# A change to a kernel

A Trainium2 kernel in raw Bass. Each change is traced through the code before it is run; then its result is given, and at the end why.

## The inputs

From the reference program:

~~~python
D_MODEL = 1024
BATCH = 1
SEQ = 2048
DEPTH = 1
CHUNK = 64
EPS = 1e-6
GLA_HEADS = 4
GLA_DK = D_MODEL // 2 // GLA_HEADS
GLA_DV = D_MODEL // GLA_HEADS
GLA_RANK = 16
GLA_TAU = 16.0
SWA_HD = 64
SWA_HEADS = D_MODEL // SWA_HD
SWA_KV_HEADS = max(SWA_HEADS // 8, 1)
WINDOW = 128
WINDOW_CHUNKS = max(WINDOW // CHUNK, 1)
ROPE_THETA = 10000.0
GLA_QK = GLA_HEADS * GLA_DK
GLA_V = GLA_HEADS * GLA_DV
SWA_Q = SWA_HEADS * SWA_HD
SWA_KV = SWA_KV_HEADS * SWA_HD
SPLITS = (GLA_QK, GLA_QK, GLA_V, GLA_RANK, GLA_V, SWA_Q, SWA_KV, SWA_KV, SWA_Q, D_MODEL, D_MODEL)
D_IN = GLA_QK + GLA_QK + GLA_V + GLA_RANK + GLA_V + SWA_Q + SWA_KV + SWA_KV + SWA_Q + D_MODEL + D_MODEL
kernel_name = "hybrid_gla_swa_sink_gated_merge"
_drawn_inputs = setup_inputs
def setup_inputs(seed: int = 0) -> dict:
    key = jax.random.key(seed)
    ks = jax.random.split(key, 16)
    f32 = jnp.float32
    x = jax.random.normal(ks[0], (BATCH, SEQ, D_MODEL), f32)
    offset = jax.random.randint(ks[1], (BATCH, 1), 0, 4096, dtype=jnp.int32)
    positions = (offset + jnp.arange(SEQ, dtype=jnp.int32)[None, :]).astype(jnp.int32)
    g_pre = 1.0 + 0.02 * jax.random.normal(ks[2], (DEPTH, D_MODEL), f32)
    w_in = jax.random.normal(ks[3], (DEPTH, D_MODEL, D_IN), f32) * D_MODEL ** -0.5
    w_decay_up = jax.random.normal(ks[4], (DEPTH, GLA_RANK, GLA_QK), f32) * GLA_RANK ** -0.5
    b_decay_up = 0.1 * jax.random.normal(ks[5], (DEPTH, GLA_QK), f32)
    g_gla = 1.0 + 0.02 * jax.random.normal(ks[6], (DEPTH, GLA_HEADS, GLA_DV), f32)
    attn_sinks = 0.5 * jax.random.normal(ks[7], (DEPTH, SWA_HEADS), f32)
    w_branch_gla = jax.random.normal(ks[8], (DEPTH, GLA_V, D_MODEL), f32) * GLA_V ** -0.5
    w_branch_swa = jax.random.normal(ks[9], (DEPTH, SWA_Q, D_MODEL), f32) * SWA_Q ** -0.5
    b_merge = 0.02 * jax.random.normal(ks[10], (DEPTH, 2 * D_MODEL), f32)
    w_out = jax.random.normal(ks[11], (DEPTH, D_MODEL, D_MODEL), f32) * D_MODEL ** -0.5
    g_post = 1.0 + 0.02 * jax.random.normal(ks[12], (DEPTH, D_MODEL), f32)
    return {"x": x, "positions": positions, "g_pre": g_pre, "w_in": w_in,
            "w_decay_up": w_decay_up, "b_decay_up": b_decay_up, "g_gla": g_gla,
            "attn_sinks": attn_sinks, "w_branch_gla": w_branch_gla, "w_branch_swa": w_branch_swa,
            "b_merge": b_merge, "w_out": w_out, "g_post": g_post}
def setup_inputs(seed=0):
    import zlib
    import numpy as np
    out = dict(_drawn_inputs(seed))
    spreads = {}
    factors = {'g_gla': 3.944, 'attn_sinks': 8.0, 'b_merge': 8.0, 'g_post': 4.081}
    for name, (base, spread) in spreads.items():
        noise = np.random.default_rng([zlib.crc32(name.encode()), seed]).standard_normal(out[name].shape)
        drawn = base * np.exp(spread * noise) if base else spread * noise
        out[name] = __import__('jax').numpy.asarray(drawn.astype(out[name].dtype))
    for name, factor in factors.items():
        out[name] = (out[name] * factor).astype(out[name].dtype)
    return out
~~~

## The kernel

This version passes the check below. Parts that the changes do not touch are left out, as marked.

~~~python
import numpy as np
import concourse.bass as bass
from concourse import mybir
from contextlib import ExitStack
from collections import namedtuple
P = 128
D = 1024
SEQ = 2048
SB = 1024
NSB = SEQ // SB
HT = SB // 2
NT = SB // P
KH = 4
HEADS_A, DK, DV = 4, 128, 256
CH = 64
HD = 64
RANK = 16
TAU = 16.0
EPS = 1e-6
NEG = -1e30
NEWTON = 3
K1 = 1024
ORDER = ([("v", 0), ("kvB", 0), ("qB", 0), ("qB", 1), ("zB", 0), ("zB", 1), ("qB", 2), ("qB", 3), ("zB", 2),
          ("zB", 3)]
         + [("qk", 0), ("qk", 1), ("v", 1), ("zA", 0), ("zA", 1),
            ("qk", 2), ("qk", 3), ("v", 2), ("v", 3), ("zA", 2), ("zA", 3)]
         + [("mA", j) for j in range(4)] + [("mB", j) for j in range(4)]
         + [("yA", j) for j in range(4)] + [("yB", j) for j in range(4)]
         + [("out", j) for j in range(4)])
NGS = len(ORDER)
NH = 29
Group = namedtuple("Group", "n sb kind idx fast at size")
GROUPS = []
for _sb in range(NSB):
    for _n, (_kind, _idx) in enumerate(ORDER):
        _fast = _n < NH and not (_sb == 0 and _n == 0)
        _at = GROUPS[-1].at + GROUPS[-1].size if GROUPS else 0
        GROUPS.append(Group(len(GROUPS), _sb, _kind, _idx, _fast, _at, 7 if _fast else 8))
NG = len(GROUPS)
NS = GROUPS[-1].at + GROUPS[-1].size
SLOT = [(g, i) for g in GROUPS for i in range(g.size)]
BASE = [GROUPS[sb * NGS].at for sb in range(NSB)]
YBASE = [GROUPS[sb * NGS + NH].at for sb in range(NSB)]
def at(s):
    return SLOT[s] if 0 <= s < NS else (None, -1)
def step(s, r):
    g, i = at(s - r) if s >= r else (None, -1)
    return g if i == 0 else None
FAST = [g.n for g in GROUPS if g.fast]
ROPED = ("kvB", "qB")
STORED = [g.n for g in GROUPS if g.kind not in ("yB",) and not (g.kind == "out" and g.sb == NSB - 1)]
FINISHED = [g.n for g in GROUPS if g.fast and g.kind not in ("qk", "v")]
ROPES = [g.n for g in GROUPS if g.kind in ROPED]
def upto(groups, n):
    return sum(1 for m in groups if m < n)
def group_no(sb, kind, idx):
    return sb * NGS + ORDER.index((kind, idx))
FAST_ORDER = ("B11", "T2", "T1", "T3", "B21", "T4", "B22")
FAST_TOKENS = ("A11", "S2", "S1", "S3", "A12", "A22", "S4")
PLAIN_ORDER = ("B11", "B21", "B12", "B22")
FIRST_ORDER = ("B11", "B12", "B21", "B22")
QUARTER = {"B11": 0, "B12": 1, "B21": 2, "B22": 3}
Operand = namedtuple("Operand", "n g name start end")
OPERANDS = []
OPERAND_NO = {}
for _g in GROUPS:
    for _j, _name in enumerate(FAST_ORDER if _g.fast else PLAIN_ORDER if _g.n else FIRST_ORDER):
        OPERAND_NO[_g.n, _name] = len(OPERANDS)
        OPERANDS.append(Operand(len(OPERANDS), _g, _name, _g.at + _j, _g.at + _j + (0 if _g.fast else 4)))
NWB = 7
HI_AHEAD, LO_AHEAD = 5, 4
HI_AT = {}
LO_AT = {}
for _o in OPERANDS:
    HI_AT[_o.start - HI_AHEAD] = _o
    LO_AT[_o.start - LO_AHEAD] = _o
H_SLOT = [dict(A11=0, S2=1, S1=2, S3=3, A12=4, A22=5, S4=6, A21=3)]
GA_SLOT, GB_SLOT, Y_SLOT = [], [], []
for _sb in range(NSB):
    _h = H_SLOT[_sb]
    GA_SLOT.append(dict(A11=_h["A11"], A12=_h["S2"], A21=_h["S1"], A22=_h["S3"]))
    GB_SLOT.append(dict(A11=_h["A12"], A12=_h["A22"], A21=_h["S4"], A22=_h["A11"]))
    Y_SLOT.append(dict(A11=_h["S2"], A12=_h["S1"], A21=_h["S3"], A22=7))
    H_SLOT.append(dict(A11=_h["A22"], S2=_h["S4"], S1=_h["A11"], S3=_h["S2"], A12=_h["S1"], A22=_h["S3"],
                       S4=_h["A12"]))
QUARTERS = ("A11", "A12", "A21", "A22")
Fill = namedtuple("Fill", "n sb what name place load split free")
FILLS = []
def fill(sb, what, name, place, load, split, free):
    FILLS.append(Fill(len(FILLS), sb, what, name, place, load, split, free))
for _name in ("A11", "A12", "A21", "A22", "S1", "S2", "S4", "S3"):
    fill(0, "h", _name, H_SLOT[0][_name], -1, dict(S1=2, S2=4, S4=5, S3=7).get(_name, -1),
         5 if _name == "S3" else -1)
for _sb in range(NSB):
    _e = YBASE[_sb]
    for _name, _load, _split, _free in (("A11", -10, -6, -7), ("A12", -9, -5, -6), ("A21", 1, 2, -5),
                                        ("A22", 2, 3, -4)):
        fill(_sb, "ga", _name, GA_SLOT[_sb][_name], _e + _load, _e + _split, _e + _free)
    for _name, _load, _split, _free in (("A11", 8, 11, -3), ("A12", 11, 14, -2), ("A21", 14, 17, -1),
                                        ("A22", 17, 27, 26)):
        fill(_sb, "gb", _name, GB_SLOT[_sb][_name], _e + _load, _e + _split, _e + _free)
    if _sb + 1 < NSB:
        for _name, _load, _split, _free in (("A11", 60, 64, 59), ("S2", 61, 66, 62), ("S1", 68, 70, 63),
                                            ("S4", 70, 74, 58), ("S3", 76, 91, 90), ("A12", 78, 92, 91),
                                            ("A22", 93, 95, 94)):
            fill(_sb + 1, "h", _name, H_SLOT[_sb + 1][_name], _e + _load, _e + _split, _e + _free)
FILL_NO = {(f.sb, f.what, f.name): f.n for f in FILLS}
NHEAD = 8
SPLIT_AT = {f.split: f for f in FILLS if f.split >= 0}
TABLES = 9
BLOB = 6
LR = (18, 19)
DECAY = {26 + 8 * t // 3: t for t in range(NT)}
VT_AT = GROUPS[1].at
SWA = {55 + 5 * n: n for n in range(16)}
GLA = {138 + 15 * n // 4: n for n in range(16)}
SUMS = 2
SQUARES = {64 + 2 * t: t for t in range(NT)}
RSTD = 80
RB = {88: 0, 93: 1}
HPREP = {97 + 22 * j: j for j in range(KH)}
NORM = {97 + 6 * x: x for x in range(16)}
GATE_BUFS = 2
NORM_BUFS = 3
def col_sums_on_vector(g):
    return 1 <= g.n % NGS <= 9
def rel(s):
    sb = 1 if s >= BASE[1] else 0
    return sb, s - BASE[sb]
def two_pi_parts(n):
    rest, parts = 2 * np.pi, []
    for _ in range(n - 1):
        unit = 2.0 ** (np.floor(np.log2(abs(rest))) - 6)
        part = float(np.round(rest / unit) * unit)
        parts.append(part)
        rest -= part
    return parts + [float(np.float32(rest))]
COLS = dict(gpre=8, ggla=8, bmerge=16, gpost=8, inv_freq=1, half_pi=1, one=1, ind=2, ones=2, sinks=16)
NCOLS = sum(COLS.values())
LRW0 = 512
LATER0 = LRW0 + 12 * 6 * RANK
NBLOB = LATER0 + P
NBLOB_OUT = 9
class Block:
    def __init__(self, nc, start):
        self.nc, self.top = nc, start
    def take(self, nbytes):
        start = self.top
        self.top = start + (nbytes + 31) // 32 * 32
        return start
    def tile(self, name, shape, dt, start=None):
        nbytes = 4 * int(np.prod(shape[1:]))
        return self.nc.alloc_sbuf_tensor_at(name, list(shape), dt,
                                            offset=self.take(nbytes) if start is None else start)
def build(nc, x, xq, w, wd, wlr, pos, cols, mats, out):
    f32, f32r, i32 = mybir.dt.float32, mybir.dt.float32r, mybir.dt.int32
    ALU, ACT, AX = mybir.AluOpType, mybir.ActivationFunctionType, mybir.AxisListType
    def spill(name, shape, dt=f32):
        return nc.dram_tensor(name, list(shape), dt, kind="Internal").ap()
    qb_d = spill("qb_d", [16 * HD, SEQ])
    kb_d = spill("kb_d", [2 * HD, CH + SEQ])
    vb_d = spill("vb_d", [CH + SEQ, 2 * HD])
    zb_d = spill("zb_d", [D, SEQ])
    qa_d = spill("qa_d", [HEADS_A * DK, SEQ])
    ka_d = spill("ka_d", [HEADS_A * DK, SEQ])
    va_d = spill("va_d", [D, SEQ])
    za_d = spill("za_d", [D, SEQ])
    ma_d = spill("ma_d", [D, SEQ])
    mb_d = spill("mb_d", [D, SEQ])
    ya_d = spill("ya_d", [D, SEQ])
    ga_d = spill("ga_d", [D, SEQ])
    gb_d = spill("gb_d", [D, SEQ])
    raw_d = spill("raw_d", [D, SB])
    dw_d = spill("dw_d", [SEQ, HEADS_A * DK])
    h_d = {name: spill(f"h_{name}", [P, KH, HT]) for name in FAST_TOKENS}
    tab_d = spill("tab_d", [2, HD // 2, SEQ])
    blob_d = spill("blob_d", [P, NBLOB])
    with ExitStack() as ctx:
        mem = Block(nc, (nc.sbuf_base + 31) // 32 * 32)
        tile = mem.tile
        a_hi, a_lo, a_at = [], [], []
        for n in range(7):
            start = mem.take(16 * K1)
            a_at.append(start)
            a_hi.append(tile(f"a_hi{n}", [P, KH, HT], f32r, start))
            a_lo.append(tile(f"a_lo{n}", [P, KH, HT], f32r, start + 8 * K1))
        w_hi = [tile(f"w_hi{n}", [P, KH, P], f32r) for n in range(NWB)]
        w_lo = [tile(f"w_lo{n}", [P, KH, P], f32r) for n in range(NWB)]
        w_raw = [tile(f"w_raw{n}", [P, 4, KH * P], f32) for n in range(2)]
        t_at = [mem.take(2 * K1) for _ in range(3)]
        t3, t1, t2 = (tile(f"t_{n}", [P, KH * P], f32, t_at[k]) for k, n in enumerate("312"))
        ct_at = [mem.take(2 * K1) for _ in range(4)]
        ct = [tile(f"ct{n}", [P, HT], f32, ct_at[n]) for n in range(4)]
        u2_at = mem.take(2 * K1)
        u2 = tile("u2", [P, HT], f32, u2_at)
        tmp_at = [mem.take(2 * K1) for _ in range(2)]
        tmp = [tile(f"tmp{n}", [P, HT], f32, tmp_at[n]) for n in range(2)]
        m = mem.take(22 * K1 + 512)
        stage_at = mem.take(18 * K1)
        xs = tile("xs", [P, 4, KH, HT], f32, m)
        s1_raw = tile("s1_raw", [P, KH, HT], f32, m + 32 * K1)
        sq = [tile(f"sq{n}", [P, 2, HT], f32, a_at[6] + 4 * K1 * n) for n in range(2)]
        pos_i = tile("pos_i", [P, HT], i32, u2_at)
        r_abs = tile("r_abs", [P, HT], f32, u2_at)
        wd_raw = tile("wd_raw", [P, 512], f32, ct_at[0])
        wd_hi = tile("wd_hi", [P, 512], f32r, ct_at[1])
        wd_lo = tile("wd_lo", [P, 512], f32r, ct_at[2])
        lr_raw = tile("lr_raw", [P, 12, RANK], f32, ct_at[3])
        lr_w = tile("lr_w", [P, 12, 2 * RANK], f32r, t_at[2])
        later_raw = tile("later_raw", [P, P], f32, t_at[0])
        later_f = tile("later_f", [P, P], f32r, t_at[0] + 512)
        zeros = tile("zeros", [P, P], f32, a_at[6] + 8 * K1)
        blob = tile("blob", [P, NBLOB], f32r, m)
        lrk = tile("lrk", [P, SB], f32r, m + 8 * K1)
        d_at = (m + 16 * K1, stage_at + 8 * K1)
        soft = [tile(f"soft{n}", [P, 512], f32, d_at[n]) for n in range(2)]
        la_lo = [tile(f"la_lo{n}", [P, 512], f32r, d_at[n]) for n in range(2)]
        log_a = [tile(f"log_a{n}", [P, 512], f32, d_at[n] + 2 * K1) for n in range(2)]
        la_hi = [tile(f"la_hi{n}", [P, 512], f32r, d_at[n] + 4 * K1) for n in range(2)]
        q_s = [tile(f"q_s{n}", [P, 4, P], f32, m + 2 * K1 * n) for n in range(2)]
        kw_s = [tile(f"kw_s{n}", [P, CH + P], f32, m + 4 * K1 + 768 * n) for n in range(2)]
        v_s = [tile(f"v_s{n}", [P, 2, HD], f32, m + 5 * K1 + 512 + 512 * n) for n in range(2)]
        z_s = tile("z_s", [P, 4, P], f32, m + 6 * K1 + 512)
        prob = [tile(f"prob{n}", [P, 8, P], f32, m + 8 * K1 + 512 + 4 * K1 * n) for n in range(2)]
        prob_t = tile("prob_t", [P, 8, P], f32, m + 16 * K1 + 512)
        gb = tile("gb", [P, 4, P], f32, m + 20 * K1 + 512)
        q_g = [tile(f"q_g{n}", [P, 2, P], f32, m + 5 * K1 * n) for n in range(2)]
        k_g = [tile(f"k_g{n}", [P, 2, P], f32, m + 5 * K1 * n + K1) for n in range(2)]
        v_g = [tile(f"v_g{n}", [P, 4, P], f32, m + 5 * K1 * n + 2 * K1) for n in range(2)]
        d_g = [tile(f"d_g{n}", [P, 2 * P], f32, m + 5 * K1 * n + 4 * K1) for n in range(2)]
        z_g = tile("z_g", [P, 4, P], f32, m + 10 * K1)
        kd = tile("kd", [P, 2 * DK], f32, m + 12 * K1)
        vt = tile("vt", [P, 2 * DV], f32, m + 13 * K1)
        s_mid = tile("s_mid", [P, 2, DV], f32, m + 15 * K1)
        o_n = tile("o_n", [P, 4, P], f32, m + 17 * K1)
        ga = tile("ga", [P, 4, P], f32, m + 19 * K1)
        a_at.append(m)
        a_hi.append(tile("a_hi7", [P, KH, HT], f32r, m))
        a_lo.append(tile("a_lo7", [P, KH, HT], f32r, m + 8 * K1))
        gate = [[tile(f"gate{b}{n}", [P, HT], f32, m + (0, 16 * K1)[k] + 2 * K1 * n) for n in range(2)]
                for k, b in enumerate("ab")]
        ya = [tile("ya0", [P, HT], f32, m + 20 * K1), tile("ya1", [P, HT], f32, stage_at + 16 * K1)]
        acc = [tile(f"acc{n}", [P, HT], f32, m + 16 * K1 + 2 * K1 * n) for n in range(2)]
        tab = tile("tab", [P, 2, SB], f32, stage_at)
        v_tm = tile("v_tm", [P, 4, P], f32, stage_at + 16 * K1)
        rb = tile("rb", [P, 2, HT], f32, stage_at)
        x_tok = [tile(f"x_tok{n}", [P, D], f32, stage_at + 4 * K1 + 4 * K1 * n) for n in range(2)]
        hx = [tile(f"hx{n}", [P, HT], f32, stage_at + 4 * K1 + 2 * K1 * n) for n in range(7)]
        n_raw = [tile(f"n_raw{n}", [P, HT], f32, stage_at + 4 * K1 + 2 * K1 * n) for n in range(NORM_BUFS)]
        n_x = [tile(f"n_x{n}", [P, HT], f32, stage_at + 10 * K1 + 2 * K1 * n) for n in range(NORM_BUFS)]
        fill_in = [tile(f"fill_in{n}", [P, KH, HT], f32, stage_at + 8 * K1 * n) for n in range(2)]
        end = H_SLOT[NSB - 1]
        keep = [tile(f"keep{n}", [P, 8, HT], f32, a_at[end[q]]) for n, q in enumerate(("A11", "A22"))]
        x_end = [tile("x_end0", [P, 8, HT], f32, a_at[end["S4"]]), tile("x_end1", [P, 8, HT], f32, stage_at)]
        state = tile("state", [P, HEADS_A, DV], f32)
        mat_s = tile("mat_s", [P, P], f32)
        col_s = tile("col_s", [P, NCOLS], f32)
        gate_g = tile("gate_g", [P, 8], f32)
        half_b = tile("half_b", [P, 16], f32)
        nsink = tile("nsink", [P, 16], f32)
        decay_s = tile("decay_s", [P, HEADS_A, NT, 2], f32)
        r_sm = tile("r_sm", [P, 10, NT], f32)
        tp = tile("tp", [P, 8], f32)
        ntop = [tile(f"ntop{n}", [P, 8], f32) for n in range(2)]
        sd = tile("sd", [P, 8], f32)
        se = tile("se", [P, 8], f32)
        den = [tile(f"den{n}", [P, 8], f32) for n in range(2)]
        g_sm = [tile(f"g_sm{n}", [P, 10, 2], f32) for n in range(2)]
        cs, c0 = {}, 0
        for name, width in COLS.items():
            cs[name] = col_s[:, c0:c0 + width]
            c0 += width
        ident = mat_s
        pu = [ctx.enter_context(nc.psum_tensor(f"pu{b}", [P, HT], f32)) for b in range(3)]
        pm = [ctx.enter_context(nc.psum_tensor(f"pm{b}", [P, HT], f32)) for b in range(5)]
        def sem(name):
            return ctx.enter_context(nc.semaphore(name))
        const_in, pos_in, prep_in, tab_in, blob_in = (sem(n) for n in ("const_in", "pos_in", "prep_in", "tab_in",
                                                                       "blob_in"))
        xs_in = [sem(f"xs_in{q}") for q in range(4)]
        raw_in = [sem(f"raw_in{n}") for n in range(2)]
        fill_ok = [sem(f"fill_in_ok{n}") for n in range(2)]
        ct_out = [sem(f"ct_out{n}") for n in range(4)]
        blob_out, tab_out, pad_out, vtm_out, gb_out, ga_out, h_out = (
            sem(n) for n in ("blob_out", "tab_out", "pad_out", "vtm_out", "gb_out", "ga_out", "h_out"))
        dw_out = [sem(f"dw_out{n}") for n in range(2)]
        swa_in = [sem(f"swa_in{n}") for n in range(2)]
        swa_z_in = sem("swa_z_in")
        gla_in = [sem(f"gla_in{n}") for n in range(2)]
        gla_z_in = sem("gla_z_in")
        gate_in = [sem(f"gate_in{n}") for n in range(2)]
        ya_in = [sem(f"ya_in{n}") for n in range(2)]
        xt_in = [sem(f"xt_in{n}") for n in range(2)]
        hx_in = sem("hx_in")
        norm_in = [sem(f"norm_in{n}") for n in range(NORM_BUFS)]
        norm_out = [sem(f"norm_out{n}") for n in range(NORM_BUFS)]
        x_end_in = [sem(f"x_end_in{n}") for n in range(2)]
        end_out = sem("end_out")
        prod_ok, lr_ok, lg_ok, sf_ok, vtr_ok, sc_ok, pt_ok, pv_ok, tr_ok, up_ok, rd_ok, ot_ok, sum_ok, rb_ok = (
            sem(n) for n in ("prod_ok", "lr_ok", "lg_ok", "sf_ok", "vtr_ok", "sc_ok", "pt_ok", "pv_ok", "tr_ok",
                             "up_ok", "rd_ok", "ot_ok", "sum_ok", "rb_ok"))
        w_hi_ok, p1_ok, tanh_ok, a_hi_ok, y_hi_ok, sq_head_ok, prep_a_ok, sin_ok, lrk_hi_ok, act_seq = (
            sem(n) for n in ("w_hi_ok", "p1_ok", "tanh_ok", "a_hi_ok", "y_hi_ok", "sq_head_ok", "prep_a_ok",
                             "sin_ok", "lrk_hi_ok", "act_seq"))
        cos_ok = sem("cos_ok")
        soft_ok, la_hi_ok, dw_ok, vtm_ok, exp_ok, pt_a_ok, vt_ok, o_sq_ok, o_n_ok, out_ok, rb_sb_ok, x_sq_ok = (
            sem(n) for n in ("soft_ok", "la_hi_ok", "dw_ok", "vtm_ok", "exp_ok", "pt_a_ok", "vt_ok", "o_sq_ok",
                             "o_n_ok", "out_ok", "rb_sb_ok", "x_sq_ok"))
        c_ok = [sem(f"c_ok{n}") for n in range(4)]
        f_ok = [sem(f"f_ok{n}") for n in range(4)]
        plain_ok = sem("plain_ok")
        u2_ok, u4_ok, t3_ok, t1_ok, t2_ok, t4_ok, a_lo_d_ok, dve_seq, prep_d_ok, trig_ok, rstd_ok = (
            sem(n) for n in ("u2_ok", "u4_ok", "t3_ok", "t1_ok", "t2_ok", "t4_ok", "a_lo_d_ok", "dve_seq",
                             "prep_d_ok", "trig_ok", "rstd_ok"))
        h_ok, s_ok, lrk_lo_ok, log_ok, la_lo_ok, ntop_ok, p_ok, pt_d_ok, gb_ok = (
            sem(n) for n in ("h_ok", "s_ok", "lrk_lo_ok", "log_ok", "la_lo_ok", "ntop_ok", "p_ok", "pt_d_ok", "gb_ok"))
        kd_ok, st_ok, o_r_ok, ga_ok, ya_ok, yb_ok, y_ok, hx_ok, n_stt_ok = (
            sem(n) for n in ("kd_ok", "st_ok", "o_r_ok", "ga_ok", "ya_ok", "yb_ok", "y_ok", "hx_ok", "n_stt_ok"))
        w_lo_ok, a_lo_p_ok, y_lo_ok, acc_ok, n_add_ok, zero_ok, ones_ok, e_add_ok = (
            sem(n) for n in ("w_lo_ok", "a_lo_p_ok", "y_lo_ok", "acc_ok", "n_add_ok", "zero_ok", "ones_ok",
                             "e_add_ok"))
        def as_f32(ap):
            return ap.bitcast(f32)
        def flat(ap):
            return ap.rearrange("p a b -> p (a b)")
        def fast_no(g):
            return upto(FAST, g.n)
        def ct_free(eng, g, n):
            eng.wait_ge(ct_out[n], 16 * upto(STORED, g.n))
            if (g.kind == "yB" and g.idx) or (g.kind == "out" and g.idx == 0):
                eng.wait_ge(y_lo_ok, 16 * g.sb + 4 * ((g.idx or 4) - 1) + n + 1)
        def col_sum_waits(eng, g, name):
            n = fast_no(g)
            if name == "T4":
                eng.wait_ge(w_lo_ok, OPERAND_NO[g.n, "T2"] + 1)
                eng.wait_ge(t2_ok, n + 1)
            elif n:
                eng.wait_ge(w_lo_ok, OPERAND_NO[FAST[n - 1], "T4" if name == "T2" else name] + 1)
            if name == "T3":
                eng.wait_ge(raw_in[g.n % 2], 16 * (g.n // 2 + 1))
            elif name == "T2":
                eng.wait_ge(t3_ok, n + 1)
        def col_sum(tt, g, name):
            raw = w_raw[g.n % 2]
            if name == "T3":
                tt(t3[:, :], raw[:, 3, :], raw[:, 1, :], ALU.subtract).then_inc(t3_ok, 1)
            elif name == "T1":
                tt(t1[:, :], raw[:, 1, :], raw[:, 0, :], ALU.subtract).then_inc(t1_ok, 1)
            elif name == "T2":
                tt(t2[:, :], t3[:, :], raw[:, 0, :], ALU.add).then_inc(t2_ok, 1)
            else:
                tt(t2[:, :], raw[:, 2, :], t2[:, :], ALU.subtract).then_inc(t4_ok, 1)
        def tile_done(eng, g, n):
            if g.kind == "yA":
                eng.wait_ge(ya_ok, 16 * g.sb + 4 * g.idx + n + 1)
            elif g.kind == "out":
                eng.wait_ge(out_ok, 16 * g.sb + 4 * g.idx + n + 1)
            elif not g.fast:
                eng.wait_ge(plain_ok, n + 1)
            elif g.kind in ("qk", "v") or (n == 0 and g.kind not in ROPED):
                eng.wait_ge(c_ok[n], fast_no(g) + 1)
            else:
                eng.wait_ge(f_ok[n], upto(FINISHED if n else ROPES, g.n) + 1)
        def bank_of(g, i):
            if g.fast:
                return (0, 1, 2, 1, 0, 1, 2)[i]
            return plain_no(g, i // 2 if g.n else 2 * (i // 4) + i % 2) % 3
        def plain_no(g, c):
            return c if g.n == 0 else (g.n % NGS - NH) * 4 + c
        HEAD_PART = dict(A11=(xs[:, 0, :, :], h_ok, 4), A12=(xs[:, 1, :, :], h_ok, 8),
                         A21=(xs[:, 2, :, :], h_ok, 12), A22=(xs[:, 3, :, :], h_ok, 16),
# ... lines 372 to 375 left out
        def _(sp):
            def go(dst, src, done):
                sp.dma_start(dst, src).then_inc(done, 16)
            def load_w(n):
                go(w_raw[n % 2][:, :, :], w[n % NGS], raw_in[n % 2])
            def load_fill(f):
                before = f.n - 2
# ... lines 383 to 385 left out
                if f.what == "h":
                    if f.name == "A11":
                        sp.wait_ge(h_out, 16 * 7 * KH)
                    go(fill_in[k][:, :, :], h_d[f.name], fill_ok[k])
                    return
                if f.what == "ga":
                    if f.name == "A11":
# ... lines 393 to 425 left out
            def stored(n):
                for c in ct_out:
                    sp.wait_ge(c, 16 * upto(STORED, n + 1))
# ... lines 429 to 449 left out
            def load_swa_z(sb, job):
                n = 16 * sb + job
                g, t = divmod(job, NT)
                t0 = sb * SB + t * P
                if t == 0:
                    stored(group_no(sb, "zB", 2 * g + 1))
                sp.wait_ge(gb_ok, n)
                go(z_s[:, :, :], zb_d[g * 512:(g + 1) * 512, t0:t0 + P].rearrange("(e p) t -> p e t", p=P), swa_z_in)
# ... lines 458 to 477 left out
            def load_gla_z(sb, job):
                n = 16 * sb + job
                pr, t = divmod(job, NT)
                t0 = sb * SB + t * P
                sp.wait_ge(ga_ok, n)
                go(z_g[:, :, :], za_d[pr * 512:(pr + 1) * 512, t0:t0 + P].rearrange("(e p) t -> p e t", p=P), gla_z_in)
            def branch_tile(sb, c):
                j, n = divmod(c, 4)
                e = 2 * j + n % 2
                t0 = sb * SB + (n // 2) * HT
                return slice(e * P, (e + 1) * P), slice(t0, t0 + HT)
            def load_gate(sb, c):
                b = c % 2
# ... lines 491 to 672 left out
        def _(pe):
            tr = nc.tensor.transpose
            def mm(dst, weights, moving, start=True, stop=True, again=False):
                if again:
                    return nc.tensor.matmul(dst, weights, moving, start=start, stop=stop, skip_group_check=True)
                return nc.tensor.matmul(dst, weights, moving, start=start, stop=stop)
            def fill_ready(sb, what, name):
                n = FILL_NO[sb, what, name]
                pe.wait_ge(a_lo_d_ok, n + 1)
                pe.wait_ge(a_lo_p_ok, n + 1)
            def bank_wait(g, i):
                n = fast_no(g)
                if g.fast:
# ... lines 686 to 699 left out
                    if g.n == 1 and i < 3:
                        pe.wait_ge(plain_ok, (4, 2, 3)[i])
                    if g.n % NGS == 0 and i < 3:
                        pe.wait_ge(out_ok, 16 * g.sb - 2 + i)
                elif g.n == 0:
# ... lines 705 to 716 left out
            def product(s):
# ... lines 718 to 731 left out
                if g.kind in ("yA", "yB"):
                    if g.idx == 0:
                        fill_ready(g.sb, "ga" if g.kind == "yA" else "gb", name)
                elif g.kind != "out" and (g.n % NGS == 0 or (g.n == 1 and name[0] == "S")):
                    fill_ready(g.sb, "h", name)
                bank_wait(g, i)
# ... lines 738 to 764 left out
            def decay_logits(n):
                t = n % NT
                pe.wait_ge(lrk_lo_ok, 2 * (n // NT) + 1 + t // 4)
                pe.wait_ge(ones_ok, n // NT + 1)
                if t < 2:
                    pe.wait_ge(lrk_lo_ok, 2 * (n // NT) + t + 1)
                else:
                    pe.wait_ge(dw_ok, n - 1)
                mm(pm[t % 2][:, :], lrk[0:98, t * P:(t + 1) * P], blob[0:98, 0:512]).then_inc(lg_ok, 1)
            def decay_sums(n):
                pe.wait_ge(la_lo_ok, n + 1)
                pe.wait_ge(dw_ok, n)
                b = n % 2
                for k, part in enumerate((la_hi, la_lo)):
                    mm(pm[4][:, :], blob[:, LATER0:NBLOB], part[b][:, :], start=k == 0, stop=k == 1)
                for h in range(HEADS_A):
                    ins = mm(pm[b][:, 2 * h:2 * h + 2], log_a[b][:, h * DK:(h + 1) * DK], cs["ind"])
                ins.then_inc(sf_ok, 1)
            def value_transposes(sb, half):
                g = GROUPS[sb * NGS + 1]
                for n in (2 * half, 2 * half + 1):
                    pe.wait_ge(c_ok[n], fast_no(g) + 1)
                if half == 0:
                    pe.wait_ge(vtm_ok, 2 * sb + 1)
                for n in range(2):
                    for t in range(4):
                        ins = tr(pm[4][:, t * P + n * HD:t * P + (n + 1) * HD],
                                 ct[2 * half + n][HD:P, t * P:(t + 1) * P], ident[HD:P, HD:P])
                ins.then_inc(vtr_ok, 1)
            def scores(n):
                b = n % 2
                pe.wait_ge(swa_in[b], (n // 2 + 1) * 16 * 5)
                pe.wait_ge(exp_ok, n)
                for e in range(4):
                    for par in range(2):
                        dims = slice(par * HD, (par + 1) * HD)
                        for c in range(2):
                            rows = slice(c * CH, (c + 1) * CH)
                            ins = mm(pm[par][rows, e * P:(e + 1) * P], q_s[b][dims, e, rows],
                                     kw_s[b][dims, c * CH:c * CH + P])
                ins.then_inc(sc_ok, 1)
            def prob_transposes(n):
                pe.wait_ge(p_ok, n + 1)
                if n % 16 == 0:
                    pe.wait_ge(f_ok[1], upto(FINISHED, group_no(n // 16, "qB", 3)) + 1)
                pe.wait_ge(pt_a_ok, n)
                pe.wait_ge(pt_d_ok, n)
                for hh in range(8):
                    ins = tr(pm[2 + hh // 4][:, (hh % 4) * P:(hh % 4 + 1) * P], prob[n % 2][:, hh, :], ident[:, :])
                ins.then_inc(pt_ok, 1)
# ... lines 815 to 827 left out
            def key_transposes(n):
                pe.wait_ge(gla_in[n % 2], (n // 2 + 1) * 16 * 4)
                if n:
                    pe.wait_ge(kd_ok, n)
                    pe.wait_ge(ga_ok, n - 1)
                for h in range(2):
                    tr(pm[0][:, h * P:(h + 1) * P], k_g[n % 2][:, h, :], ident[:, :])
                for e in range(4):
                    ins = tr(pm[1][:, e * P:(e + 1) * P], v_g[n % 2][:, e, :], ident[:, :])
                ins.then_inc(tr_ok, 1)
            def state_updates(n):
                pe.wait_ge(kd_ok, n + 1)
                pe.wait_ge(vt_ok, n + 1)
                pe.wait_ge(o_r_ok, n)
                for h in range(2):
                    for c in range(2):
                        rows = slice(c * CH, (c + 1) * CH)
                        ins = mm(pm[2 + c][:, h * DV:(h + 1) * DV], kd[rows, h * DK:(h + 1) * DK],
                                 vt[rows, h * DV:(h + 1) * DV])
                ins.then_inc(up_ok, 1)
            def state_reads(n):
                pe.wait_ge(st_ok, n + 1)
                pe.wait_ge(o_n_ok, n)
                pr = n % 16 // NT
                for h in range(2):
                    for c, src in enumerate((s_mid[:, h, :], state[:, 2 * pr + h, :])):
                        rows = slice(c * CH, (c + 1) * CH)
                        ins = mm(pm[4][rows, h * DV:(h + 1) * DV], q_g[n % 2][:, h, rows], src)
                ins.then_inc(rd_ok, 1)
            def out_transposes(n):
                pe.wait_ge(o_n_ok, n + 1)
                for e in range(4):
                    ins = tr(pm[1][:, e * P:(e + 1) * P], o_n[:, e, :], ident[:, :])
                ins.then_inc(ot_ok, 1)
            def out_sums(sb, half, bank):
                pe.wait_ge(acc_ok, 14 * sb + 12 + 2 * half)
                for t in range(4):
                    c = 2 * (4 * half + t)
                    ins = mm(bank[:, c:c + 2], acc[half][:, t * P:(t + 1) * P], cs["ones"])
                ins.then_inc(sum_ok, 1)
            def spread_rstd(bank, half, width):
                for t in range(4):
                    ins = mm(bank[:, t * P:(t + 1) * P], r_sm[:, 5, 4 * half + t:4 * half + t + 1]
                             .broadcast_to([P, P]), ident[:, :])
                ins.then_inc(rb_ok, 1)
# ... lines 873 to 927 left out
        def _(act):
            A = nc.scalar.activation
            seq = {"n": 0}
            def link(ins):
                seq["n"] += 1
                ins.then_inc(act_seq, 1)
                act.wait_ge(act_seq, seq["n"])
            def split_w(o):
                if o.name in QUARTER:
                    act.wait_ge(raw_in[o.g.n % 2], 16 * (o.g.n // 2 + 1))
                    src = w_raw[o.g.n % 2][:, QUARTER[o.name], :]
                else:
                    done, src = {"T3": (t3_ok, t3), "T1": (t1_ok, t1), "T2": (t2_ok, t2), "T4": (t4_ok, t2)}[o.name]
                    act.wait_ge(done, fast_no(o.g) + 1)
                    src = src[:, :]
                if o.n >= NWB:
                    act.wait_ge(prod_ok, OPERANDS[o.n - NWB].end + 1)
                A(flat(w_hi[o.n % NWB][:, :, :]), src, ACT.Copy).then_inc(w_hi_ok, 1)
# ... lines 946 to 958 left out
            def squares(q):
                act.wait_ge(xs_in[q], 16)
                for part in range(2):
                    if q:
                        act.wait_ge(sum_ok, 2 * q - 1 + part)
                    A(flat(sq[part][:, :, :]), flat(xs[:, q, 2 * part:2 * part + 2, :]), ACT.Square) \
                        .then_inc(sq_head_ok, 1)
# ... lines 966 to 981 left out
            for s in range(NS + 10):
# ... lines 983 to 1070 left out
                if g and g.fast:
# ... lines 1072 to 1108 left out
                    elif i == 4:
                        act.wait_ge(prod_ok, s + 1)
                        ct_free(act, g, 0)
                        if g.n % NGS == 2:
                            act.wait_ge(vtr_ok, 2 * g.sb + 2)
                        A(ct[0][:, :], pu[0][:, :], ACT.Copy).then_inc(c_ok[0], 1)
# ... lines 1115 to 1150 left out
        def _(dve):
            V = nc.vector
            TT, TS, STT = V.tensor_tensor, V.tensor_scalar, V.scalar_tensor_tensor
            seq = {"n": 0}
            prep = {"n": 0}
            def link(ins):
                seq["n"] += 1
                ins.then_inc(dve_seq, 1)
                dve.wait_ge(dve_seq, seq["n"])
            def trig(ins):
                prep["n"] += 1
                ins.then_inc(trig_ok, 1)
                dve.wait_ge(trig_ok, prep["n"])
# ... lines 1164 to 1166 left out
            def whole_turns(scale):
                trig(TS(turns[:, :], ang[:, :], float(1 / (2 * np.pi * scale)), magic, ALU.mult, ALU.add))
                trig(TS(turns[:, :], turns[:, :], -magic, scale, ALU.add, ALU.mult))
            def take_turns(part):
                trig(STT(ang[:, :], turns[:, :], -part, ang[:, :], ALU.mult, ALU.add))
            def rstd(mean, t, y, done):
                link(TS(t.bitcast(i32), mean.bitcast(i32), 1, None, ALU.arith_shift_right))
                link(TS(y.bitcast(i32), t.bitcast(i32), -1, 0x5F3759DF, ALU.mult, ALU.add))
                for k in range(NEWTON):
                    link(STT(t, y, -0.5, mean, ALU.mult, ALU.mult))
                    link(TT(t, t, y, ALU.mult))
                    ins = STT(y, t, 1.5, y, ALU.add, ALU.mult)
                    if k == NEWTON - 1:
                        ins.then_inc(done, 1)
                    else:
                        link(ins)
            def split_fill(f):
                dve.wait_ge(a_hi_ok, 2 * f.n + 1)
                src = fill_in[(f.n - NHEAD) % 2] if f.n >= NHEAD else HEAD_PART[f.name][0]
                hi, lo = a_hi[f.place], a_lo[f.place]
                if f.n < NHEAD and f.name == "S4":
                    dve.wait_ge(pad_out, 32)
                TT(flat(lo[:, 0:2, :]), flat(src[:, 0:2, :]), as_f32(flat(hi[:, 0:2, :])), ALU.subtract) \
                    .then_inc(a_lo_d_ok, 1)
            def col_sums(g, name):
                col_sum_waits(dve, g, name)
                col_sum(TT, g, name)
# ... lines 1194 to 1239 left out
            def turned(g, half):
                x1, x2 = ct[2 * half], ct[2 * half + 1]
                rows = slice(0, HD) if g.kind == "kvB" else slice(0, P)
                TT(x1[rows, :], x1[rows, :], tmp[1][rows, :], ALU.subtract).then_inc(f_ok[2 * half], 1)
                TT(x2[rows, :], x2[rows, :], tmp[0][rows, :], ALU.add).then_inc(f_ok[2 * half + 1], 1)
# ... lines 1245 to 1270 left out
            for s in range(NS + 10):
# ... lines 1272 to 1413 left out
                if g and g.fast:
                    n = fast_no(g)
                    early = g.n % NGS == 2
                    if i == 1:
                        dve.wait_ge(prod_ok, s + 1)
# ... lines 1419 to 1501 left out
        def _(pool):
            G = nc.gpsimd
            TT = G.tensor_tensor
            def split_w(o):
                pool.wait_ge(w_hi_ok, o.n + 1)
                if o.name in QUARTER:
                    src = w_raw[o.g.n % 2][:, QUARTER[o.name], :]
                else:
                    src = {"T3": t3, "T1": t1, "T2": t2, "T4": t2}[o.name][:, :]
                TT(flat(w_lo[o.n % NWB][:, :, :]), src, as_f32(flat(w_hi[o.n % NWB][:, :, :])), ALU.subtract) \
                    .then_inc(w_lo_ok, 1)
            def split_fill(f):
                pool.wait_ge(a_hi_ok, 2 * f.n + 2)
                src = fill_in[(f.n - NHEAD) % 2] if f.n >= NHEAD else HEAD_PART[f.name][0]
                hi, lo = a_hi[f.place], a_lo[f.place]
                TT(flat(lo[:, 2:4, :]), flat(src[:, 2:4, :]), as_f32(flat(hi[:, 2:4, :])), ALU.subtract) \
                    .then_inc(a_lo_p_ok, 1)
# ... lines 1519 to 1564 left out
TRIG = 20
INS = ["x", "xq", "w", "wd", "wlr", "pos", "cols", "mats"]
def kernel(x, positions, g_pre, w_in, w_decay_up, b_decay_up, g_gla, attn_sinks,
# ... lines 1568 to 1571 left out
    first = dict(qA=0, kA=512, vA=1024, lr=2048, zA=2064, qB=3088, kB=4112, vB=4240, zB=4368, mA=5392, mB=6416)
    w = np.zeros((NGS, P, 4, KH, P), np.float32)
    f = np.arange(HD // 2)
    for n, (kind, j) in enumerate(ORDER):
# ... lines 1576 to 1592 left out
        w[n] = chunk.transpose(2, 1, 3, 0, 4).reshape(P, 4, KH, P)
    w = w.reshape(NGS, P, 4, KH * P)
    wd = np.zeros((P, HEADS_A * DK), np.float32)
    wd[:96] = np.tile(np.asarray(w_decay_up)[0], (6, 1))
# ... lines 1597 to 1605 left out
    parts = dict(gpre=np.asarray(g_pre)[0].reshape(8, P).T, ggla=np.asarray(g_gla)[0].reshape(8, P).T,
                 bmerge=np.asarray(b_merge)[0].reshape(16, P).T, gpost=np.asarray(g_post)[0].reshape(8, P).T,
                 inv_freq=np.tile(inv_freq, 4)[:, None], half_pi=np.full((P, 1), np.pi / 2),
# ... lines 1609 to 1616 left out
    arrays = {"x": x0, "xq": np.ascontiguousarray(xq), "w": np.ascontiguousarray(w), "wd": wd, "wlr": wlr,
              "pos": np.ascontiguousarray(pos.astype(np.int32)), "cols": np.ascontiguousarray(cols),
              "mats": np.concatenate([np.eye(P, dtype=np.float32), later.astype(np.float32)], axis=1)}
    nc = bacc.Bacc("TRN2", target_bir_lowering=False, num_devices=1, dynamic_dma_scratch_size=768)
    args = [nc.dram_tensor(f"in_{n}", arrays[n].shape, mybir.dt.from_np(arrays[n].dtype),
                           kind="ExternalInput").ap() for n in INS]
    out = nc.dram_tensor("out_y", (D, SEQ), mybir.dt.float32, kind="ExternalOutput").ap()
    build(nc, *args, out)
    r = run(nc, [{f"in_{n}": arrays[n] for n in INS}], core_ids=[0])
    return np.ascontiguousarray(r.results[0]["out_y"].T).reshape(1, SEQ, D)
~~~

## The check

Each version is built for the chip and then run in the instruction-level simulator with its race detector on. The run must end, and the outputs must be finite and agree with the reference within bounds. A version can fail by a data race, a semaphore race, a deadlock, NaN or inf, wrong values, a read of memory that it has not written, or a refusal by the build. The simulator fills memory that was never written with NaN and refuses most reads of bytes that still belong to an earlier tile.

## Change 1, to the kernel above

~~~diff
--- before.py
+++ after.py
@@ -123,7 +123,7 @@
 GATE_BUFS = 2
 NORM_BUFS = 3
 def col_sums_on_vector(g):
-    return 1 <= g.n % NGS <= 9
+    return False
 def rel(s):
     sb = 1 if s >= BASE[1] else 0
     return sb, s - BASE[sb]
~~~

### Trace

1. The only hunk makes `col_sums_on_vector(g)` return False for every group. It touches no shape, index, bank or address. It touches which engine issues `col_sum`: tiles `t1`, `t2`, `t3`, reads of `w_raw`, and semaphores `t3_ok`, `t1_ok`, `t2_ok`, `t4_ok`. The call sites are left out.

2. Groups affected: `g.n % NGS` from 1 to 9 in both blocks. `NGS` is 10+11+8+8+4 = 41, and fast groups are 0..28 except n=0 of block 0. Vector had groups 1..9 and 42..50; groups 10..28, 41 and 51..69 were already off it. The helper takes `tt` as an argument, and GpSimd defines `TT = G.tensor_tensor`, so the other side already has this form.

3. Is the operation legal on GpSimd? The slices of `w_raw`, and `t1`, `t2` and `t3`, are fp32 in SBUF, 128 partitions by 512 columns; no PSUM operand occurs. Subtract and add of two SBUF inputs suit that engine, and its `split_w` already does the same. It is slower there, which changes timing only.

4. Does the sequence within a group need Vector's order? T3 waits `raw_in` and increments `t3_ok`. T2 waits `t3_ok >= n+1` before reading `t3`. T4 waits `t2_ok >= n+1` before the in-place rewrite of `t2`. The Trainium skill says consecutive GpSimd instructions are no barrier between its cores; these are elementwise with equal partitions, and the two dependent pairs have semaphore waits anyway.

5. Reuse of the tiles, first trip: group 1 has `fast_no` 0, so the `elif n` arm adds no wait. Group 2 has n=1: T3 waits `w_lo_ok` for group 1's T3. Group 0 has operands 0..3, so group 1's T3 is operand 4+3 = 7 and the wait is 8. That `split_w` follows `w_hi_ok`, so both ScalarE's read and GpSimd's read of `t3` are over. T2 waits on the previous T4 the same way. A middle trip, group 10, formerly crossed from Vector to GpSimd under those waits; group 42 crossed back. The last group, 69, is unchanged.

6. Could GpSimd wait on itself? T4 waits `w_lo_ok` for the same group's T2, which GpSimd itself increments. T2 is second in `FAST_ORDER`, so its low split sits at slot `at+1-4 = at-3`; T4, sixth, has high split at `at+5-5 = at` and low at `at+1`. Slots between leave room for T4's sum. For group 1, `at` = 8: splits at 5, 8 and 9, all inside the loop from 0. The call offsets are unseen, but the same engine already handles groups 10..28 with these lags, and group 41 after a plain group of 8 slots. No cycle shows.

7. Are the counts still single-writer? `t3_ok`, `t1_ok`, `t2_ok`, `t4_ok` each get one increment per fast group; ScalarE waits `fast_no + 1`. The group order is kept, and one issuer now replaces two. Nothing meets a wait early.

8. First-use hazard: `t3` lies at `t_at[0]`, shared with `later_raw` and `later_f`; `t2` lies at `t_at[2]`, shared with `lr_w`, 12*32*4 = 1536 bytes. These preparation tiles are used before group 1, and `blob_out` counts the stores to `blob_d`. Does group 1's first T3 wait for those stores? `col_sum_waits` has no `blob_out` term; only `raw_in[1] >= 16` precedes T3. If Vector's preparation alone waited for them, GpSimd would lose that order. The preparation and sync lines are left out, so no missing order can be shown, and this stays the main risk.

9. Does the low split read the right bytes? `split_w` on GpSimd waits `w_hi_ok`, and ScalarE's high split waits the T semaphore, so T data is complete before either read. `w_raw` reuse by `load_w` has waits in unseen lines; the low split of T4 comes after the T4 sum in any case, as does ScalarE's conversion of T4.

10. Could heavier GpSimd load starve a partner in block 1? Its norm and accumulator work runs by slots like the rest, so delay shifts times without removing waits. Nothing printed makes a count unreachable.

11. Weighed: the semaphore chain is engine-neutral and values are identical. The riskiest new access is GpSimd's first write of `t3` for group 1 over `later_f`, preceded in print only by `raw_in`; later writes are closed by the `w_lo_ok` wait. The forecast is a pass, with a data race at that first write as the alternative.

Verdict before the run: it passes the check (chance of passing: 64 in 100).

### Result

The version failed with a data race.

~~~text
RaceCondition: Single-core race (core 0)
WRITE(t_3_79) without proper synchronization with prior op WRITE(later_raw_100) that updates prep_in to 48, but this WRITE only waited on prep_in >= 0. The prior op is SDMA packets on HWDGE queue of SP (qSPDynamicHW) engines 0,1,2,3,4,5,6,7,8,9,10,11,12,13,14,15 (#11 on engine 0).
Prior Instruction I-203 :  SP DMACopy out=[dt.float32@later_raw_100_set:[[128, 128], [1, 128]]] in=[dt.float32@in_mats_set+128:[[256, 128], [1, 128]]] queue=qSPDynamicHW mode=Copy oob_is_err=True cce_op=AluOpType.bypass single_packet=False ant_dge_precooked=True  update:S[prep_in]+=16
Current Instruction I-21297 :  PL TensorTensor wait:S[raw_in1]>=16 out=[dt.float32@t_3_79_set:[[512, 128], [1, 512]]] in=[dt.float32@w_raw1_78_set+1536:[[2048, 128], [1, 512]], dt.float32@w_raw1_78_set+512:[[2048, 128], [1, 512]]] op=AluOpType.subtract  update:S[t3_ok]++1
~~~

## Trying a fix

Step 8 found this fault: GpSimd's first `T3` writes `t3` after only `raw_in[1] >= 16`, while the DMA into `later_raw` takes `prep_in` to 48. The nine `blob_out` stores, likely after all preparation, close `later_f` and `lr_w` as well, so the wait belongs before the first `T3`.

~~~diff
--- before.py
+++ after.py
@@ -339,4 +339,6 @@
             if name == "T3":
                 eng.wait_ge(raw_in[g.n % 2], 16 * (g.n // 2 + 1))
+                if n == 0:
+                    eng.wait_ge(blob_out, 16 * NBLOB_OUT)
             elif name == "T2":
                 eng.wait_ge(t3_ok, n + 1)
~~~

The stores read results made from `later_raw`, so their full count, 16 * 9 = 144, should order its DMA and readers before `t3`. The later `T2` sum on GpSimd inherits the wait for `lr_w`. The total of 144, the order behind the stores and the absence of a cycle rest on left-out lines. An unseen preparation tile over `t1` could also race. A pass is the likelier end. Chance of passing: 76 in 100.

The patched version failed with a data race.

~~~text
RaceCondition: Single-core race (core 0)
WRITE(t_3_79) without proper synchronization with prior op WRITE(t_3_79) which is Pool instruction #16, but this WRITE is only synchronized with Pool instructions through #4.
Prior Instruction I-21299 :  PL TensorTensor wait:S[blob_out]>=144 out=[dt.float32@t_3_79_set:[[512, 128], [1, 512]]] in=[dt.float32@w_raw1_78_set+1536:[[2048, 128], [1, 512]], dt.float32@w_raw1_78_set+512:[[2048, 128], [1, 512]]] op=AluOpType.subtract  update:S[t3_ok]++1
Current Instruction I-17002 : DVE TensorTensor wait:S[blob_out]>=144 out=[dt.float32@t_3_79_set:[[512, 128], [1, 512]]] in=[dt.float32@w_raw1_78_set+1536:[[2048, 128], [1, 512]], dt.float32@w_raw1_78_set+512:[[2048, 128], [1, 512]]] op=AluOpType.subtract  update:S[t3_ok]++1
~~~

### A second try, on top of the first

The run shows that the first cause was incomplete: the `prep_in` race is gone, but a fault that it hid now shows. GpSimd's I-21299 (Pool #16) and Vector's I-17002 both write `t3` and increment `t3_ok`; Vector is ordered only through Pool #4. Both read `w_raw1` at offsets 1536 and 512, the `T3` sum. The added `blob_out >= 144` belongs to `fast_no` 0, so both are group 1's. A left-out Vector call likely issues that group whatever the predicate says, while its False makes GpSimd issue it too. One issuer must remain. `return g.n == 1` restores Vector as the only one there and leaves groups 2 to 9 and 42 to 50 on GpSimd. Guarding `col_sums` instead would rest on unseen calls. The added wait then has no purpose and goes.

~~~diff
--- before.py
+++ after.py
@@ -124,5 +124,5 @@
 NORM_BUFS = 3
 def col_sums_on_vector(g):
-    return False
+    return g.n == 1
 def rel(s):
     sb = 1 if s >= BASE[1] else 0
@@ -339,6 +339,4 @@
             if name == "T3":
                 eng.wait_ge(raw_in[g.n % 2], 16 * (g.n // 2 + 1))
-                if n == 0:
-                    eng.wait_ge(blob_out, 16 * NBLOB_OUT)
             elif name == "T2":
                 eng.wait_ge(t3_ok, n + 1)
~~~

Group 1 runs as in the passing kernel, with one increment per sum. GpSimd's first `T3` is group 2's, behind `w_lo_ok >= 8`; the low split counted there follows ScalarE's read and Vector's write, which orders the preparation too. The remaining risk is a left-out Vector call that also issues another moved group, such as 42, regardless of the predicate. No count or space changes, so a pass is likely. Chance of passing: 87 in 100.

The patched version passed the check.

The pass shows that the race is gone once the predicate is true for group 1. By the predicate groups 2 to 9 and 42 to 50 go to GpSimd, although the calls that read it are left out. The patched version was not run on a chip. It cures the fault and gives up the change for group 1. Both tries guessed at left-out lines; the Vector call stays unseen.

## Why change 1 failed

A tile needs one issuer for each sum, or a semaphore order between the two writers; one engine's queue does not order the other engine's instructions. With `return False`, GpSimd took up group 1's T3, and the second run shows that Vector still issued it. So the sum did not move: it was doubled, and the missing order against the `later_raw` load was only the first clash of the extra write. A wait before that write left the second writer in place, and also a second increment of `t3_ok` for one group, which `act.wait_ge(done, fast_no(o.g) + 1)` counts as one.

Before the change Vector alone wrote group 1's `t3`, likely after its own preparation; those lines are left out. From group 2 onward the `w_lo_ok` wait orders the GpSimd write after the earlier users.

On a chip, the Trainium skill says engines synchronize only through semaphores and that data has landed only at the full DMA count. Nothing printed orders the extra write against the load, so `later_raw` could land over `t3`, or `t3` could overwrite the matrix before use; harm is possible, not run.

The trace in hindsight. Step 8 found the place and the one wait printed there: "only `raw_in[1] >= 16` precedes T3". It then closed with "no missing order can be shown" and gave the danger to the stores counted by `blob_out`, while the first reported prior op is a load. Step 11 should have ranked this above a pass, and its "the semaphore chain is engine-neutral" is false for group 1's first T3, which had relied on order that Vector carried.

Step 7's "one issuer now replaces two" is false as well. For group 1 the change made two issuers out of one, so "one increment per fast group" fails there too. The call sites are left out, as step 1 says, and the count needed them: the predicate's printed value cannot show that Vector stops. Step 7's "Nothing meets a wait early" and step 9's "T data is complete before either read" fall with it: once both writers of group 1 have incremented `t3_ok`, it stands at 2, and ScalarE can pass its wait for group 2's `T3` before that sum is written. Step 5 dealt with later groups correctly, but its "first trip" took comfort from group 2.

To carry over. When a change moves work to another engine, first check at every call site that the old engine stops issuing it, so that each sum and increment has one issuer. Then, for the first write of a reused buffer, list that instruction's own waits and the new engine's earlier ones, and check that they reach the last access, DMA loads included, of every earlier tile at the same address.
